# A change to a kernel

A Trainium2 kernel in raw Bass. Each change is traced through the code before it is run; then its result is given, and at the end why.

## The inputs

From the reference program:

~~~python
D_MODEL = 1024
BATCH = 1
SEQ = 512
DEPTH = 1
MLSTM_HEADS = 4
MLSTM_WIDTH = D_MODEL
MLSTM_VDIM = MLSTM_WIDTH // MLSTM_HEADS
MLSTM_QKDIM = MLSTM_VDIM // 2
MLSTM_CONV = 4
MLSTM_CHUNK = 64
S5_WIDTH = D_MODEL // 2
S5_GROUP = 16
S5_GROUPS = S5_WIDTH // S5_GROUP
S5_STATE = 64
S5_DT_MIN = 1e-3
S5_DT_MAX = 1e-1
FFN_HIDDEN = ((8 * D_MODEL // 3 + 127) // 128) * 128
FFN_CONV = 3
ALPHA = (2.0 * DEPTH) ** 0.25
BETA = (8.0 * DEPTH) ** -0.25
LN_EPS = 1e-5
IN_SIZES = (MLSTM_WIDTH, MLSTM_WIDTH, MLSTM_HEADS, MLSTM_HEADS, S5_WIDTH, D_MODEL, D_MODEL)
IN_WIDTH = sum(IN_SIZES)
IN_SPLITS = tuple(int(s) for s in np.cumsum(IN_SIZES)[:-1])
F_OFF = 2 * MLSTM_WIDTH + MLSTM_HEADS
_first_inputs = first_inputs
_narrow_inputs = first_inputs
D_MIX = D_MODEL
ATT_HEADS = 8
HEAD_DIM = 64
D_ATT = ATT_HEADS * HEAD_DIM
D_CONV = D_MIX - D_ATT
DILATED_PATTERNS = ((128, 1), (512, 4), (2048, 16))
ROPE_THETA = 500000.0
ROT_DIM = HEAD_DIM // 4
CONV_WIDTH = 31
def setup_inputs(seed=0):
    out = dict(first_inputs(seed))
    for name, value in second_inputs(seed + 1).items():
        if name != "x":
            out[name + "_2"] = value
    return out
def setup_inputs(seed=0):
    import zlib
    import numpy as np
    out = dict(_drawn_inputs(seed))
    spreads = {}
    factors = {'mem_2': 4.172,
     'norm_mix_g_2': 8.0,
     'conv_b_2': 8.0,
     'conv_ln_g_2': 8.0,
     'conv_ln_b_2': 8.0,
     'norm_x_g_2': 8.0,
     'norm_mem_g_2': 8.0,
     'w_xq_2': 4.916,
     'w_xk_2': 4.942,
     'w_xv_2': 3.941,
     'w_xo_2': 3.923,
     'norm_mlp_g_2': 37.452,
     'norm_final_g_2': 7.784}
    for name, (base, spread) in spreads.items():
        noise = np.random.default_rng([zlib.crc32(name.encode()), seed]).standard_normal(out[name].shape)
        drawn = base * np.exp(spread * noise) if base else spread * noise
        out[name] = __import__('jax').numpy.asarray(drawn.astype(out[name].dtype))
    for name, factor in factors.items():
        out[name] = (out[name] * factor).astype(out[name].dtype)
    return out
~~~

## The kernel

This version passes the check below. Parts that the changes do not touch are left out, as marked.

~~~python
import concourse.bass as bass
from concourse import mybir
from contextlib import ExitStack
import math
import numpy as np
F32 = mybir.dt.float32
F32R = mybir.dt.float32r
ALU = mybir.AluOpType
ACT = mybir.ActivationFunctionType
AX = mybir.AxisListType
P = 128
S = 512
TT = S // P
D = 1024
KD = D // P
H1 = 4
VD = D // H1
# ... lines 18 to 25 left out
LC = 8
NC = S // LC
# ... lines 28 to 37 left out
H2 = 8
HD2 = 64
DA = H2 * HD2
AT = DA // P
CW = 31
HALO = (CW - 1) // 2
NMEM = 256
MT = NMEM // P
# ... lines 46 to 50 left out
EPS = 1e-6
PATTERNS = ((128, 1), (512, 4), (2048, 16))
NEG = -1e30
# ... lines 54 to 72 left out
    def up(self, key=0):
        self.n += self.by
        if self.open:
            self.at[key] = self.n
        assert self.at[key] == self.n, key
        return self.sem, self.by
# ... lines 79 to 86 left out
    def up(self, key=0):
        return self.whole.up((self.name, key))
# ... lines 89 to 96 left out
    def wait_ge(self, sem, value):
        if self.seen.get(id(sem), 0) < value:
            self.seen[id(sem)] = value
            self.engine.wait_ge(sem, value)
    def step(self):
        self.n += 1
        return self.done, 1
    def settle(self):
        if self.n:
            self.wait_ge(self.done, self.n)
        return self.engine
def part_4(buf, a, b, c):
    return buf[:, 0:a * b * c].rearrange("p (a b c) -> p a b c", a=a, b=b)
def part(buf, at, *shape):
    n = 1
    for s_ in shape:
        n *= s_
    v = buf[:, at:at + n]
    if len(shape) == 2:
        return v.rearrange("p (a b) -> p a b", a=shape[0])
    if len(shape) == 3:
        return v.rearrange("p (a b c) -> p a b c", a=shape[0], b=shape[1])
    return v
def build(nc, io, out):
    with ExitStack() as ctx:
        def sem(name):
            return ctx.enter_context(nc.semaphore(name))
        def signal(name, order=None, by=1):
            return Signal(sem(name), order, by)
# ... lines 126 to 129 left out
        def products(name, *kinds):
            whole = signal(name)
            return [Stage(whole, kind) for kind in kinds]
        te, sc, ve, gp_, sy = nc.tensor, nc.scalar, nc.vector, nc.gpsimd, nc.sync
        pe, act, dve, pool, sp = (Waits(e, sem(f"{n}_step")) for n, e in (("pe", te), ("act", sc), ("dve", ve), ("pool", gp_), ("sp", sy)))
        banks = ctx.enter_context(nc.psum_tensor("banks", [P, 8 * 512], F32))[:, :]
        bank = [banks[:, 512 * i:512 * (i + 1)] for i in (0, 2, 4, 6, 1, 3, 5, 7)]
# ... lines 137 to 147 left out
        NRAW, NSPL, BW, NSCR = 3, 3, 1024, 3
        x_tok = place("x_tok", 0, [TT, D])
        h_hi = place("h_hi", 4096, [KD, S], F32R)
        h_lo = place("h_lo", 8192, [KD, S], F32R)
# ... lines 152 to 155 left out
        ident = place("ident", 21952, [P])
        ones = place("ones", 22080, [P])
        causal = place("causal", 22208, [P])
        scr = place("scr", 22336, [NSCR, 512])
        half = place("half", 23872, [4, KD])
        mod = place("mod", 23904, [4 * KD])
        stats = place("stats", 23936, [16, 6])
        sm = place("sm", 24032, [8, 16])
        aeT = place("aeT", 24160, [TT, 36])
        grow = place("grow", 24304, [D])[:, :]
        X = 25344
        mv = place("mv", X + 27824, [16, 2])
# ... lines 168 to 239 left out
        gp = [part(tmp_f, 1020 * i, S + 2) for i in range(2)]
        cv = [cv_t[:, i, :] for i in range(2)]
        aa = place("att_area", X + 2048, [23680])
# ... lines 243 to 257 stand in the diff
        xqT = place("xqT", X + 2048, [KD, S])
        xps_t = place("xps", X + 17408, [XH, TT, NMEM])
        xps = [xps_t[:, h] for h in range(XH)]
# ... lines 261 to 266 left out
        rel = place("rel", X + 16384, [4, S])
        squares = place("squares", X + 22528, [2 * TT, S])
        def col(name, i=0, n=1, p0=0, p1=P):
# ... lines 270 to 278 stand in the diff
        x_plus, x_minus, inv2 = sm[:, 5, 4:4 + TT], sm[:, 6, 4:4 + TT], sm[:, 5, 8:8 + TT]
        den_t = sm[:, 3, :].rearrange("p (t h) -> p t h", h=H1)
        def w_cols(w, kt, c, n=P):
            return w[0:kt * P, c:c + n].rearrange("(k p) c -> p k c", p=P), kt, n
# ... lines 283 to 288 left out
        def token_blocks(stage, w, r0, ncols, kt, order=None):
            ROWS[stage] = list(order or range(0, kt, 2))
            for c in range(ncols // 512):
                for g in ROWS[stage]:
                    BLOCKS[stage, c, g] = [w_rows(w, r0, c, g, min(2, kt - g))]
# ... lines 294 to 323 left out
            BLOCKS["fd1", c, g] = [w_rows(w_fd, FH * P, c, g, 2)]
        token_blocks("xv", io["w_xv_2"][0], 0, D, KD)
        for m in range(AT):
# ... lines 327 to 333 stand in the diff
            for m in range(half_ * UH, (half_ + 1) * UH):
                BLOCKS["u", m] = [w_cols(io["w_up_2"][0], KD, m * P)]
            if half_ == 0:
                token_blocks("ud0", io["w_down_2"][0], 0, D, UH)
# ... lines 338 to 340 left out
        ORDER = list(BLOCKS)
        INDEX = {key: i for i, key in enumerate(ORDER)}
        SLOT = {("mix", 0, 4): 9, ("mix", 0, 6): 10, ("mix", 1, 0): 11, ("mix", 1, 2): 12, ("mix", 1, 4): 3, ("mix", 1, 6): 4, ("fd1", 1, FH - 1): 5, ("fd1", 1, 8): 6, ("ud1", 1, UH - 4): 7, ("ud1", 1, UH - 2): 8}
        BEFORE, AHEAD, held, turn_ = {}, [], {}, 0
        for key in ORDER:
# ... lines 346 to 361 left out
        for n, (p_, kk) in enumerate(ADA_ORDER):
# ... lines 363 to 377 left out
        for r_, (key, parts) in enumerate(STREAM):
# ... lines 379 to 388 left out
        def slot_views(bufs, key):
            at, res = 0, []
            for _, a, b in BLOCKS[key]:
                res.append(bufs[SLOT[key]][:, at:at + a * b].rearrange("p (a b) -> p a b", a=a))
                at += a * b
# ... lines 394 to 400 stand in the diff
        s5_in = signal("s5_in", 7, 16)
        us_rows_out, us_chunks_in = signal("us_rows_out", US, 16), signal("us_chunks_in", LC, 16)
# ... lines 403 to 412 left out
        turned = signal("turned")
        ada_col = signal("ada_col_done")
# ... lines 415 to 421 stand in the diff
        lo_made = signal("w_lo_set", HALVES)
        qk_in = [signal(f"qk{i}_in", [(h, n) for h in (i, i + 2) for n in range(2)], 16) for i in range(2)]
# ... lines 424 to 450 left out
        h1_sv, h2_sv, cn_sv = stages("turned_biased", h1=range(0, KD, 2), h2=range(0, KD, 2), cn=AT)
# ... lines 452 to 454 left out
        mix_r, fd0_r, fd1_r, out_r, xo_r, ud0_r, ud1_r = stages("tile_taken", mix=TT, fd0=CTT, fd1=TT, out=CTT, xo=CTT, ud0=CTT, ud1=TTC)
# ... lines 456 to 481 left out
        mem_sq, mem_norm = stages("mem_normed", squares=MT, normed=MT)
        xk_out = signal("xk_out", KD)
# ... lines 484 to 499 stand in the diff
        cn_hs, cn_ls = signal("cn_hi_set", AT), signal("cn_lo_set", AT)
        xq_out = signal("xq_out", KD)
# ... lines 502 to 506 left out
        bank_at, freed, sums_free, taps_free = {}, [None] * 8, {}, []
        turn = {"acc": 0, "misc": 0}
        XV_BANKS = [(0, 4), (1, 5)]
        ring = {"acc": [0, 1, 2, 3], "misc": [4, 5, 6, 7]}
        def take(which, key, free):
            turn[which] = (turn[which] + 1) % len(ring[which])
            b = bank_at[key] = ring[which][turn[which]]
            if freed[b]:
                pe.wait_ge(*freed[b])
            freed[b] = free
            return bank[b]
        def at(hi, lo, i, t=None):
            s_ = slice(0, hi.shape[2]) if t is None else slice(t * P, (t + 1) * P)
            return hi[:, i, s_], lo[:, i, s_]
        def block(key, whole=True):
# ... lines 522 to 524 left out
        def product(key, ps, wv, kt, hi, lo, ready, i0=0, i1=None):
            half_ = kt // 2
            for first in range(i0, i1 or kt, half_):
# ... lines 528 to 536 left out
                for i in range(first, first + half_):
                    rh, _ = at(hi, lo, i)
                    last = te.matmul(ps, wv[1][:, i, :], rh, start=False, stop=(i == kt - 1))
            if i1 is None:
                last.then_inc(*gemm.up(key))
        def feature(key, hi, lo, ready, free, n=S):
# ... lines 543 to 556 left out
        def feature_pair(keys, hi, lo, ready, frees):
# ... lines 558 to 562 left out
            for i in range(KD):
                rh, rl = at(hi, lo, i)
                pe.wait_ge(*ready[i])
                for key, ps, wv in made:
                    te.matmul(ps[:, :], wv[0][:, i, :], rh, start=(i == 0), stop=False)
                    te.matmul(ps[:, :], wv[0][:, i, :], rl, start=False, stop=False)
                    last = te.matmul(ps[:, :], wv[1][:, i, :], rh, start=False, stop=(i == KD - 1))
                    if i == KD - 1:
                        last.then_inc(*gemm.up(key))
        def feature_pair_high(keys, hi, lo, ready, frees):
# ... lines 573 to 577 left out
            for i in range(KD):
                rh, rl = at(hi, lo, i)
                pe.wait_ge(*ready[i])
                for key, ps, wv in made:
# ... lines 582 to 584 left out
                    te.matmul(ps[:, :], wv[0][:, i, :], rl, start=False, stop=False)
            for key, ps, wv in made:
                for i in range(KD):
                    if i % (KD // 2) == 0:
# ... lines 589 to 595 stand in the diff
            (wv,) = block(key, False)
            halves = (0, 1) if gn > 1 else (1,)
            for i in range(gn):
                pe.wait_ge(*ready[g + i])
            for t, b in enumerate(banks):
# ... lines 601 to 607 left out
                for i in range(gn):
                    pe.wait_ge(*lo_made[key, halves[i]])
                    ah, _ = at(hi, lo, g + i, t)
                    last = te.matmul(bank[b][:, :], ah, wv[1][:, i, :], start=False, stop=g == g_last and i == gn - 1)
                if g == g_last:
                    last.then_inc(*tile_done.up((stage, c, t)))
# ... lines 614 to 619 stand in the diff
            for ts in tiles:
                for c, chain in enumerate(chains):
                    for n, (g, key, part_) in enumerate(chain):
                        wv = block(key)[part_]
                        for t in ts:
# ... lines 625 to 627 left out
                            for i in range(min(2, kt - g)):
                                pe.wait_ge(*ready[g + i])
# ... lines 630 to 632 left out
                                last = te.matmul(bank[b][:, :], al, wv[0][:, i, :], start=False, stop=n == len(chain) - 1 and g + i + 1 >= min(kt, g + 2))
# ... lines 634 to 641 left out
        def transpose(key, srcs, free, which="misc"):
            ps = take(which, key, free)
            for i, s_ in enumerate(srcs):
                last = te.transpose(ps[0:s_.shape[1], i * P:i * P + s_.shape[0]], s_, ident[0:s_.shape[0], 0:s_.shape[0]])
            last.then_inc(*turned.up(key))
# ... lines 647 to 654 left out
        def other_columns(part_):
            pe.wait_ge(*ada_sum[part_])
            for f in range(KD):
                last = te.matmul(bank[bank_at["ada", part_]][:, f:f + 1], ada_acc[part_][:, f * P:(f + 1) * P], ones[:, 0:1], start=False, stop=(f == KD - 1))
# ... lines 659 to 670 left out
        def tensor():
# ... lines 672 to 808 left out
            for h in range(H1):
# ... lines 810 to 818 left out
                W = WS[h % 2]
# ... lines 820 to 901 left out
            h3_ready = [h3_lo[i] for i in range(KD)]
# ... lines 903 to 907 left out
            for t in range(TT):
                pe.wait_ge(*r_diag_set[t])
                last = te.matmul(ps[:, t * P:(t + 1) * P], ones[:, :], r_diag[:, t, :], start=True, stop=True)
            last.then_inc(*r_mm.up())
            for m in range(1, AT):
                feature(("cg", m), h_hi, h_lo, h3_ready, cg_lin[m])
                feature(("cv", m), h_hi, h_lo, h3_ready, u_mul[m])
            def turn_rotated(n):
# ... lines 916 to 963 stand in the diff
                    pe.wait_ge(*taken[f_ // 4, TT - 1])
# ... lines 965 to 973 stand in the diff
                        turn_sums("h4", 0, out_r, h4_lo)
            turn["acc"] = 3
            h4_ready = [h4_lo[i] for i in range(KD)]
            feature_halves([("xq", 0), ("xq", 1)], x_hi, x_lo, h4_ready, [xq_out[0], xq_out[1]], lambda: turn_sums("h4", 4, out_r, h4_lo))
# ... lines 978 to 991 left out
            def x_values(h):
                for i in range(2):
# ... lines 994 to 996 left out
                    for j in range(MT):
                        last = te.matmul(ps[:, :], xv[:, j, (2 * h + i) * P:(2 * h + i + 1) * P], xpT[h % 2][:, j, :], start=(j == 0), stop=(j == MT - 1))
# ... lines 999 to 1036 left out
        def ps_of(key):
            return bank[bank_at[key]]
        made = {"hi": 0, "pool": 0}
        def high_ahead(*key):
            high_to(AHEAD[INDEX[key]])
# ... lines 1042 to 1059 left out
        def act_root(tag, n, at_, row):
            act.wait_ge(*var_set[tag])
            sc.activation(sm[:, row + 1, at_:at_ + n], sm[:, row, at_:at_ + n], ACT.Sqrt).then_inc(*root.up(tag))
# ... lines 1063 to 1073 left out
        def turn_biased(stage, f, hi, scale, bias, func, sv_sig, hi_sig, lo_sig, n=S):
            sv = scr[:, f % NSCR, 0:n]
            act.wait_ge(*turned[stage, f])
            if f >= NSCR:
                act.wait_ge(*lo_sig[f - NSCR])
            sc.activation(sv, ps_of((stage, f))[:, 0:n], func, bias=bias, scale=scale).then_inc(*sv_sig.up(f))
            act.wait_ge(*sv_sig[f])
            sc.activation(hi, sv, ACT.Copy).then_inc(*hi_sig.up(f))
# ... lines 1082 to 1090 left out
        def turn_plain(stage, f, hi, scale, hi_sig, n=S):
            act.wait_ge(*turned[stage, f])
            sc.activation(hi, ps_of((stage, f))[:, 0:n], ACT.Copy, scale=scale).then_inc(*hi_sig.up(f))
        def scalar():
# ... lines 1095 to 1237 left out
            def decays(h):
                W = WS[h % 2]
# ... lines 1240 to 1376 left out
            act.wait_ge(*turned["h3", KD - 1])
            sc.dma_start(rope, io["rope"]).then_inc(*band_in.up(0))
            sc.dma_start(band, io["band"]).then_inc(*band_in.up(1))
            high_ahead("cv", 0)
            act.wait_ge(*r_mm.all)
            sc.activation(r_row, ps_of("r_row")[:, :], ACT.Copy).then_inc(*r_row_out.up())
            for m in range(AT):
                high_ahead("cg", m)
# ... lines 1385 to 1439 stand in the diff
            for f in range(4, KD):
                turn_plain("h4", f, x_hi[:, f, :], col("g_x", f), h4_hi)
            act_root("w", TT, 0, 4)
            def x_queries(m):
                for m_ in (m, m + 1):
                    high_ahead("xq", m_)
                    act.wait_ge(*gemm["xq", m_])
                    sc.activation(xqT[:, m_, :], ps_of(("xq", m_))[:, :], ACT.Copy).then_inc(*xq_out.up(m_))
            def x_exps(h):
                act.wait_ge(*x_scaled.all)
                for t in range(TT):
                    act.wait_ge(*x_neg[h, t])
                    sc.activation(xps[h][:, t, :], ps_of(("xs", h, t))[:, 0:NMEM], ACT.Exp, bias=x_mx[h][:, t:t + 1], scale=x_plus[:, t:t + 1], accum_out=x_den[h][:, t:t + 1]).then_inc(*x_p.up((h, t)))
# ... lines 1453 to 1513 left out
        def low_part(hi_sig, f, lo, src, scale, hi, lo_sig):
            dve.wait_ge(*hi_sig[f])
            ve.scalar_tensor_tensor(lo, src, scale, hi.bitcast(F32), ALU.mult, ALU.subtract).then_inc(*lo_sig.up(f))
# ... lines 1517 to 1525 left out
        def variance(tag, at_, n, row, eps, rms):
            mean, var = mv[:, at_:at_ + n, 0], mv[:, at_:at_ + n, 1]
            v, t_ = sm[:, row, at_:at_ + n], sm[:, row + 2, at_:at_ + n]
            dve.settle()
            if rms:
                ve.scalar_tensor_tensor(t_, mean, 1.0, mean, ALU.mult, ALU.mult).then_inc(*dve.step())
                dve.settle().scalar_tensor_tensor(v, t_, eps, var, ALU.add, ALU.add).then_inc(*var_set.up(tag))
            elif n <= 2:
                for u in range(n):
                    ve.tensor_scalar(v[:, u:u + 1], var[:, u:u + 1], eps, var[:, u:u + 1], ALU.add, ALU.max).then_inc(*(var_set.up(tag) if u == n - 1 else dve.step()))
            else:
                ve.scalar_tensor_tensor(v, var, eps, var, ALU.add, ALU.max).then_inc(*var_set.up(tag))
# ... lines 1538 to 1556 left out
        def row_inverse(tag, at_, n, row, shift=False):
            v, y, t_ = (sm[:, row + i, at_:at_ + n] for i in range(3))
            if n <= 2:
                column_inverse(tag, v, y, t_, n, None if shift or tag not in scale_set.at else scale_set)
                if shift:
                    dve.settle()
                    for u in range(n):
                        ve.tensor_scalar(t_[:, u:u + 1], mv[:, at_ + u, 0:1], y[:, u:u + 1], -1.0, ALU.mult, ALU.mult).then_inc(*(scale_set.up(tag) if u == n - 1 else dve.step()))
            elif shift:
                inverse(tag, v, y, t_)
                dve.settle().scalar_tensor_tensor(t_, mv[:, at_:at_ + n, 0], -1.0, y, ALU.mult, ALU.mult).then_inc(*scale_set.up(tag))
            else:
                inverse(tag, v, y, t_, scale_set if tag in scale_set.at else None)
# ... lines 1570 to 1606 left out
        def add_gated(stage, c, t, scale, taken=None):
# ... lines 1608 to 1674 left out
        def vector():
# ... lines 1676 to 1856 left out
            def diagonals(h):
                W = WS[h % 2]
# ... lines 1859 to 1863 left out
            def weighted(h):
                W = WS[h % 2]
# ... lines 1866 to 2015 left out
            def some_taps(n):
                for _ in range(n):
                    key = next(taps, None)
                    if key is None:
                        return
                    f, j = key
                    w_, acc = col("conv_w", j * AT + f), bank[7][:, :]
                    if j == 0:
                        if f == 0:
                            dve.wait_ge(*taps_free[0])
                            dve.wait_ge(*up_zero.all)
                        else:
                            dve.wait_ge(*taps_done[f - 1])
                        dve.wait_ge(*u_mul[f])
                        ve.tensor_scalar(acc, upad[:, f, 0:S], w_, col("conv_b", f), ALU.mult, ALU.add).then_inc(*dve.step())
                    elif j < CW - 1:
                        dve.settle().scalar_tensor_tensor(acc, upad[:, f, j:j + S], w_, acc, ALU.mult, ALU.add).then_inc(*dve.step())
                    else:
                        dve.settle().scalar_tensor_tensor(cacc[:, f, :], upad[:, f, j:j + S], w_, acc, ALU.mult, ALU.add).then_inc(*taps_done.up(f))
# ... lines 2035 to 2045 left out
                ve.tensor_tensor(upad[:, m, HALO:HALO + S], scr[:, m % NSCR, :], ps_of(("cv", m))[:, :], ALU.mult).then_inc(*u_mul.up(m))
                some_taps(11)
            def rotate(c):
# ... lines 2049 to 2051 left out
                dve.wait_ge(*qkv_out[c, TT - 1])
# ... lines 2053 to 2055 left out
                ve.tensor_tensor(rt[:, 1], x2, sn, ALU.mult).then_inc(*dve.step())
                ve.tensor_tensor(rt[:, 2], x2, cs, ALU.mult).then_inc(*dve.step())
                ve.tensor_tensor(rt[:, 3], x1, sn, ALU.mult).then_inc(*dve.step())
# ... lines 2059 to 2111 stand in the diff
            dve.settle().tensor_scalar(x_minus, sm[:, 5, 0:TT], -XD ** -0.5, None, ALU.mult).then_inc(*dve.step())
            ve.tensor_scalar(x_plus, sm[:, 5, 0:TT], XD ** -0.5, None, ALU.mult).then_inc(*x_scaled.up())
            def x_maxima(h):
# ... lines 2115 to 2118 left out
            def x_normalise(h):
                dve.wait_ge(*x_p[h, TT - 1])
                ve.reciprocal(x_rd[h], x_den[h]).then_inc(*dve.step())
# ... lines 2122 to 2179 left out
        def pool_low_to(i):
            while made["pool"] <= min(i, len(ORDER) - 1):
                key = ORDER[made["pool"]]
                s_, n = SLOT[key], size(key)
                for n_, part_ in enumerate((slice(0, n // 2), slice(n // 2, n))):
                    pool.wait_ge(*hi_set[key, n_])
                    gp_.tensor_tensor(W_LO[s_][:, part_], raw[:, RAW_SLOT[key], part_], W_HI[s_][:, part_].bitcast(F32), ALU.subtract).then_inc(*lo_made.up((key, n_)))
                made["pool"] += 1
        def gpsimd():
# ... lines 2189 to 2192 left out
            gp_.memset(toep, 0.0).then_inc(*toep_zero.up())
# ... lines 2194 to 2197 left out
            gp_.memset(rows[:, 0:2, :], 0.0).then_inc(*rows_zero.up())
            gp_.memset(v_tok[:, :, :, VD:VD + 2], 1.0).then_inc(*v_ones.up())
            pool_low_to(INDEX["fg", 0] + 1)
            pool.wait_ge(*turned["h2", KD - 1])
            gp_.memset(gp[0][:, 0:2], 0.0).then_inc(*pool.step())
            gp_.memset(gp[1][:, 0:2], 0.0).then_inc(*gp_zero.up())
            pool_low_to(INDEX["cg", 0] + 1)
# ... lines 2205 to 2214 stand in the diff
                sp.wait_ge(*ada_col[1])
                for i, nm in enumerate(("s5_b_re", "s5_b_im")):
                    sy.dma_start((b_re, b_im)[i], io[nm][0].rearrange("g p c -> (g p) c").rearrange("(j p) c -> p j c", p=P)).then_inc(*s5_in.up(i))
                for i, nm in enumerate(("s5_c_re", "s5_c_im")):
                    for d_ in range(2):
                        sy.dma_start(c_nat[i][:, :, d_, :], io[nm][0].rearrange("g c p -> (g c) p").rearrange("(j p) s -> p j s", p=P)).then_inc(*s5_in.up(2 + 2 * i + d_))
                sy.dma_start(causal[:, :], io["causal"]).then_inc(*s5_in.up(6))
            for i, (dst, nm) in enumerate(((cols, "cols"), (ident, "ident"))):
                sy.dma_start(dst[:, :], io[nm]).then_inc(*const_in.up(i))
            sy.dma_start(iota, io["iota"][:, 0:NC]).then_inc(*const_in.up(2))
            for i in range(2):
                sy.dma_start(x_tok[:, 2 * i:2 * i + 2, :], io["x"][0, 2 * i * P:2 * (i + 1) * P].rearrange("(t p) d -> p t d", p=P)).then_inc(*x_in[i].up())
# ... lines 2227 to 2293 left out
def _constants():
    ident = np.eye(P, dtype=np.float32)
# ... lines 2296 to 2301 left out
    i, j = np.arange(S)[:, None], np.arange(S)[None, :]
    n = np.zeros((S, S), np.int64)
    for window, d in PATTERNS:
# ... lines 2305 to 2311 stand in the diff
    cs = np.stack([np.cos(ang), np.sin(ang)]).astype(np.float32)
    rope = np.ascontiguousarray(np.tile(cs, (1, 1, H2)).reshape(2, TT, P, H2 * 8).transpose(2, 0, 1, 3))
    return {"ident": ident, "causal": causal, "iota": iota, "sel": sel, "band": band, "rope": rope}
# ... lines 2315 to 2336 left out
    return np.ascontiguousarray(np.concatenate([parts[n] for n, _ in COLS], axis=1))
def kernel(**inputs):
# ... lines 2339 to 2346 left out
    arrays, io = {}, {}
# ... lines 2348 to 2350 left out
        io[n] = nc.dram_tensor(f"in_{n}", v.shape, _mybir.dt.from_np(v.dtype), kind="ExternalInput").ap()
# ... lines 2352 to 2355 left out
~~~

## The check

Each version is built for the chip and then run in the instruction-level simulator with its race detector on. The run must end, and the outputs must be finite and agree with the reference within bounds. A version can fail by a data race, a semaphore race, a deadlock, NaN or inf, wrong values, a read of memory that it has not written, or a refusal by the build. The simulator fills memory that was never written with NaN and refuses most reads of bytes that still belong to an earlier tile.

## Change 1, to the kernel above

~~~diff
--- before.py
+++ after.py
@@ -243,15 +243,16 @@
         qk_tok = [part(aa, 2048 * i, TT, DA) for i in range(2)]
         v2 = part(aa, 4096, TT, DA)
         kT = part(aa, 6144, AT, S)
-        qz = [part(aa, 8192 + 2048 * i, AT, S) for i in range(2)]
+        qT = part(aa, 8192, AT, S)
         rope = part(aa, 12288, 2, TT, H2 * 8)
         band = part(aa, 12800, TT, S)
         upad = part(aa, 14848, AT, S + 2 * HALO)
         cacc = part(aa, 17016, AT, S)
-        probs2 = [part(aa, 19064 + 2048 * i, TT, S) for i in range(2)]
         r_diag, r_row = part(aa, 19064, TT, P), aa[:, 23160:23160 + S]
+        probs4 = [[aa[:, at_ + S * i:at_ + S * (i + 1)] for i in range(TT)] for at_ in (19064, 21112, 10240)]
+        probs4.append([grow[:, 0:S], grow[:, S:2 * S], aa[:, 12288:12288 + S], r_row])
         rt = scr[:, 0:2, :].rearrange("p a b -> p (a b)").rearrange("p (n t h c) -> p n t h c", n=4, t=TT, h=H2)
-        probT, o_tok = qk_tok[1], qk_tok[0]
+        probT = [qk_tok[1], qk_tok[0]]
         c_tok = part(aa, 14848, TT, DA)
         x_hi = place("x_hi", X + 6144, [KD, S], F32R)
         x_lo = place("x_lo", X + 10240, [KD, S], F32R)
@@ -270,9 +271,14 @@
             at = COL_AT[name] + i
             return cols[p0:p1, at:at + n]
         c_act = sm[:, 7, 0:KD]
-        mx2 = [sm[:, i, 0:TT] for i in range(2)]
-        den2 = [sm[:, 2 + i, 0:TT] for i in range(2)]
-        rd2 = sm[:, 4, 0:TT]
+        def pair_at(h, i):
+            return 8 * (h // 2 % 2) + 2 * i + h % 2
+        def att_mx(h, i):
+            return sm[:, 0, pair_at(h, i):pair_at(h, i) + 1]
+        def att_den(h, i, n=1):
+            return sm[:, 1, pair_at(h, i):pair_at(h, i) + n]
+        def att_rd(h, i, n=1):
+            return sm[:, 2, pair_at(h, i):pair_at(h, i) + n]
         x_mx = [sm[:, h % 2, 4 * (h // 2):4 * (h // 2) + TT] for h in range(XH)]
         x_den = [sm[:, 2 + h % 2, 4 * (h // 2):4 * (h // 2) + TT] for h in range(XH)]
         x_rd = [sm[:, 7, TT * h:TT * (h + 1)] for h in range(XH)]
@@ -327,7 +333,7 @@
             BLOCKS["cg", m] = [w_cols(w_in2, KD, 4 * DA + m * P)]
             BLOCKS["cv", m] = [w_cols(w_in2, KD, 3 * DA + m * P)]
         token_blocks("qkv", w_in2, 0, 3 * DA, KD)
-        token_blocks("out", io["w_out_2"][0], 0, D, KD, (4, 6, 0, 2))
+        token_blocks("out", io["w_out_2"][0], 0, D, KD)
         feature_blocks("xq", io["w_xq_2"][0], 0, KD)
         token_blocks("xo", io["w_xo_2"][0], 0, D, KD)
         for half_ in range(2):
@@ -394,7 +400,8 @@
             return res
         TAGS = ["x", "hd0", "hd1", "hd2", "hd3", "mem", "m0", "m0n", "m1", "m1n", "m2", "m2n", "f0", "f1", "f", "cv", "w", "c", "z0", "z1", "z2"]
         HI = [(h, i) for h in range(H1) for i in range(TT)]
-        H2I = [(h, i) for h in range(H2) for i in range(TT)]
+        H2I = [(2 * p_ + s_, i) for p_ in range(AT) for i in range(TT) for s_ in range(2)]
+        TURNED_BY_DVE = [(h, j) for h, j in H2I if h % 2 and j % 2]
         CTT = [(c, t) for c in range(2) for t in range(TT)]
         TTC = [(c, t) for t in range(TT) for c in range(2)]
         const_in = signal("const_in", 3, 16)
@@ -415,7 +422,7 @@
         ada_row = signal("ada_row_done")
         s5_w, s5_y, s5_k = products("s5_products_done", "inputs", "outputs", "kernel")
         qk_mm, bc_mm, kq_mm, hv_mm = products("head_products_done", "qk", "decay_rows", "kq", "values")
-        r_mm, at_s, at_v = products("att_products_done", "r_row", "scores", "values")
+        r_mm, at_s, at_v, at_r = products("att_products_done", "r_row", "scores", "values", "rd_rows")
         xs_mm, xv_mm = products("x_products_done", "scores", "values")
         HALVES = [(key, n) for key in ORDER for n in range(2)]
         hi_set = signal("w_hi_set", HALVES)
@@ -484,16 +491,19 @@
         gp_zero = signal("gp_zero", 1)
         fg_out, f_cv, f_gelu, fv_mul = (signal(n, FT) for n in ("fg_out", "f_conv", "f_gelu", "fv_mul"))
         xv_out = signal("xv_out", [(c, t) for c in range(2) for t in range(MT)])
-        qz_zero, up_zero = signal("qz_zero", 1), signal("upad_zero", 1)
+        up_zero = signal("upad_zero", 1)
         r_diag_set, r_row_out = signal("r_diag_set", TT), signal("r_row_out", 1)
         cg_lin, cg_out, cv_lin, u_mul = (signal(n, AT) for n in ("cg_lin", "cg_out", "cv_lin", "u_mul"))
         qkv_out = signal("qkv_out", [(c, t) for c in range(3) for t in range(TT)])
         roped = signal("roped", 2)
         taps_done = signal("taps_done", AT)
         q_out, k_out = signal("q_out", AT), signal("k_out", AT)
-        at_max, at_neg, at_p = (signal(n, H2I) for n in ("att_max", "att_neg", "att_p"))
-        pT_out = signal("pT_out", H2I)
-        o_out = signal("o_out", H2)
+        at_max, at_p = (signal(n, H2I) for n in ("att_max", "att_p"))
+        pT_act = signal("pT_out_by_act", [k_ for k_ in H2I if k_ not in TURNED_BY_DVE])
+        pT_dve = signal("pT_out_by_dve", TURNED_BY_DVE)
+        pT_out = {k_: (pT_dve if k_ in TURNED_BY_DVE else pT_act)[k_] for k_ in H2I}
+        at_norm = signal("att_rd_and_normed", [(n, p_) for p_ in range(AT) for n in ("rd", "normed")])
+        rd_row_out = signal("rd_row_out", AT)
         o_hs, o_ls = signal("o_hi_set", AT), signal("o_lo_set", AT)
         ct_out = signal("ct_out", TT)
         cn_set = signal("conv_normed", TT)
@@ -589,7 +599,7 @@
                         pe.wait_ge(*lo_made[key, i // (KD // 2)])
                     last = te.matmul(ps[:, :], wv[1][:, i, :], at(hi, lo, i)[0], start=False, stop=(i == KD - 1))
                 last.then_inc(*gemm.up(key))
-        def token(key, kt, hi, lo, ready, free, banks=(0, 1, 2, 3)):
+        def token(key, kt, hi, lo, ready, free, banks=(0, 1, 2, 3), between=None):
             stage, c, g = key
             g_first, g_last = (ROWS[stage][0], ROWS[stage][-1]) if stage in ROWS else (0, None)
             gn = min(2, kt - g)
@@ -614,6 +624,8 @@
                     freed[b] = free(c, t)
                 elif t == len(banks) - 1:
                     last.then_inc(*gemm.up(key))
+                if between:
+                    between(t)
             if g == g_last:
                 gemm.at[key] = None
         def tail(stage, kt, chains, hi, lo, ready, free, tiles=((0,), (1,), (2,), (3,))):
@@ -916,48 +928,60 @@
                 pe.wait_ge(*roped[n])
                 for f in range(AT):
                     transpose(("rot", n, f), [qk_tok[n][:, t, f * P:(f + 1) * P] for t in range(TT)], (q_out, k_out)[n][f])
-            def att_scores(h):
+            def att_scores(p_, i, which="score"):
+                for h in (2 * p_, 2 * p_ + 1):
+                    r0 = 64 * (h % 2)
+                    ps = take(which, ("as", h, i), at_max[h, i])
+                    pe.wait_ge(*q_out.all)
+                    pe.wait_ge(*k_out.all)
+                    te.matmul(ps[:, :], qT[r0:r0 + 64, p_, i * P:(i + 1) * P], kT[r0:r0 + 64, p_, :], start=True, stop=True, tile_position=(r0, 0)).then_inc(*at_s.up((h, i)))
+            def turn_probs(p_, j):
+                for h in (2 * p_, 2 * p_ + 1):
+                    pe.wait_ge(*at_p[h, TT - 1])
+                    transpose(("p", h, j), [probs4[h % 4][i][:, j * P:(j + 1) * P] for i in range(TT)], pT_out[h, j], "turn")
+            def att_values(p_, j):
+                ps = take("value", ("av", p_), at_norm["normed", p_]) if j == 0 else bank[bank_at["av", p_]]
+                pe.wait_ge(*qkv_out.all)
+                for h in (2 * p_, 2 * p_ + 1):
+                    r0 = 64 * (h % 2)
+                    pe.wait_ge(*pT_out[h, j])
+                    last = te.matmul(ps[r0:r0 + 64, :], v2[:, j, h * 64:(h + 1) * 64], probT[h % 2][:, j, :], start=(j == 0), stop=(j == TT - 1), tile_position=(0, r0))
+                last.then_inc(*at_v.up((p_, j)))
+            def rd_rows(p_):
+                ps = take("turn", ("rd", p_), rd_row_out[p_])
+                pe.wait_ge(*at_norm["rd", p_])
                 for i in range(TT):
-                    ps = take("misc", ("as", h, i), at_max[h, i])
-                    pe.wait_ge(*k_out.all)
-                    te.matmul(ps[:, :], qz[h % 2][:, h // 2, i * P:(i + 1) * P], kT[:, h // 2, :], start=True, stop=True).then_inc(*at_s.up((h, i)))
-            def turn_output(f):
-                pe.wait_ge(*o_out[2 * f + 1])
-                transpose(("o", f), [o_tok[:, t, f * P:(f + 1) * P] for t in range(TT)], o_ls[f])
+                    for h in (2 * p_, 2 * p_ + 1):
+                        r0 = 64 * (h % 2)
+                        last = te.matmul(ps[r0:r0 + 64, i * P:(i + 1) * P], att_rd(h, i).broadcast_to([P, 64]), ident[:, :], start=True, stop=True, tile_position=(0, r0))
+                last.then_inc(*at_r.up(p_))
+            def turn_conv():
+                pe.wait_ge(*taps_done.all)
+                for t in range(TT):
+                    transpose(("ct", t), [cacc[:, f, t * P:(t + 1) * P] for f in range(AT)], ct_out[t], "turn")
+            def turn_conv_normed():
+                pe.wait_ge(*cn_set.all)
+                for f in range(AT):
+                    transpose(("cn", f), [c_tok[:, t, f * P:(f + 1) * P] for t in range(TT)], cn_sv[f], "turn")
+            BETWEEN = {}
+            BETWEEN[2, 2] = lambda t: turn_rotated(1) if t == 0 else att_scores(0, 0, "misc") if t == 3 else None
+            BETWEEN[2, 4] = lambda t: att_scores(0, t + 1, "misc") if t < 3 else None
             for c in range(3):
                 for g in range(0, KD, 2):
-                    token(("qkv", c, g), KD, h_hi, h_lo, h3_ready, lambda c, t: qkv_out[c, t])
-                    if (c, g) == (2, 0):
+                    token(("qkv", c, g), KD, h_hi, h_lo, h3_ready, lambda c, t: qkv_out[c, t], between=BETWEEN.get((c, g)))
+                    if (c, g) == (1, 4):
                         turn_rotated(0)
-                    if (c, g) == (2, 2):
-                        turn_rotated(1)
-                    if (c, g) == (2, 4):
-                        att_scores(0)
-            ring["misc"], turn["misc"] = [0, 1, 2, 3, 4, 5, 6], 3
-            for h in range(H2):
-                pe.wait_ge(*at_p[h, TT - 1])
+            ring.update(score=[0, 1, 2, 3], turn=[4, 5], value=[6])
+            turn.update(score=3, turn=1, value=0)
+            for p_ in range(AT):
                 for j in range(TT):
-                    transpose(("p", h, j), [probs2[h % 2][:, i, j * P:(j + 1) * P] for i in range(TT)], pT_out[h, j])
-                if h + 1 < H2:
-                    att_scores(h + 1)
-                if h % 2 == 0 and h > 0:
-                    turn_output(h // 2 - 1)
-                ps = take("misc", ("av", h), o_out[h])
-                pe.wait_ge(*qkv_out.all)
-                pe.wait_ge(*pT_out[h, TT - 1])
-                for t in range(TT):
-                    for j in range(TT):
-                        last = te.matmul(ps[:, t * 64:(t + 1) * 64], probT[:, j, t * P:(t + 1) * P], v2[:, j, h * 64:(h + 1) * 64], start=(j == 0), stop=(j == TT - 1))
-                last.then_inc(*at_v.up(h))
-                if h == 3:
-                    pe.wait_ge(*taps_done.all)
-                    for t in range(TT):
-                        transpose(("ct", t), [cacc[:, f, t * P:(t + 1) * P] for f in range(AT)], ct_out[t])
-                if h == 5:
-                    pe.wait_ge(*cn_set.all)
-                    for f in range(AT):
-                        transpose(("cn", f), [c_tok[:, t, f * P:(f + 1) * P] for t in range(TT)], cn_sv[f])
-            ring["misc"], turn["misc"] = [4, 5, 6], 2
+                    if p_ + 1 < AT:
+                        att_scores(p_ + 1, j)
+                    turn_probs(p_, j)
+                    if j > 0:
+                        att_values(p_, j - 1)
+                rd_rows(p_)
+                att_values(p_, TT - 1)
             cat_ready = [o_ls[i] for i in range(AT)] + [cn_ls[i] for i in range(AT)]
             def turn_sums(stage, f, taken, free):
                 for f_ in range(f, f + 4):
@@ -965,9 +989,9 @@
                     transpose((stage, f_), [x_tok[:, t, f_ * P:(f_ + 1) * P] for t in range(TT)], free[f_])
             for c in range(2):
                 for g in ROWS["out"]:
-                    token(("out", c, g), KD, h_hi, h_lo, cat_ready, lambda c, t: out_r[c, t])
-                    if (c, g) == (0, 6):
-                        turn_output(AT - 1)
+                    token(("out", c, g), KD, h_hi, h_lo, cat_ready, lambda c, t: out_r[c, t], between=(lambda t: turn_conv() if t == 2 else None) if (c, g) == (0, 0) else None)
+                    if (c, g) == (0, 2):
+                        turn_conv_normed()
                         freed[7] = taps_done[AT - 1]
                         ring["misc"], turn["misc"] = [4, 5, 6, 7], 3
                     if (c, g) == (1, 6):
@@ -1385,55 +1409,68 @@
                 act.wait_ge(*cg_lin[m])
                 sc.activation(scr[:, m % NSCR, :], scr[:, m % NSCR, :], ACT.Sigmoid).then_inc(*cg_out.up(m))
                 high_ahead("cv", m)
-            def exps(h):
-                for i in range(TT):
-                    act.wait_ge(*at_neg[h, i])
-                    p_ = probs2[h % 2][:, i, :]
-                    sc.activation(p_, p_, ACT.Exp, bias=mx2[h % 2][:, i:i + 1], scale=HD2 ** -0.5, accum_out=den2[h % 2][:, i:i + 1]).then_inc(*at_p.up((h, i)))
+            def exps(p_, i):
+                for h in (2 * p_, 2 * p_ + 1):
+                    x = probs4[h % 4][i]
+                    act.wait_ge(*at_max[h, i])
+                    sc.activation(x, x, ACT.Exp, bias=att_mx(h, i), scale=-1.0, accum_out=att_den(h, i)).then_inc(*at_p.up((h, i)))
+            def probs_out(p_, j):
+                for h in (2 * p_, 2 * p_ + 1):
+                    if (h, j) not in TURNED_BY_DVE:
+                        act.wait_ge(*turned["p", h, j])
+                        if p_ > 0:
+                            act.wait_ge(*at_v[p_ - 1, j])
+                        sc.activation(probT[h % 2][:, j, :], ps_of(("p", h, j))[:, :], ACT.Copy).then_inc(*pT_act.up((h, j)))
+            def rd_row(p_):
+                act.wait_ge(*at_r[p_])
+                if p_ >= 2:
+                    act.wait_ge(*o_ls[p_ - 2])
+                sc.activation(scr[:, p_ % 2, :], ps_of(("rd", p_))[:, :], ACT.Copy).then_inc(*rd_row_out.up(p_))
+            def values_hi(p_):
+                act.wait_ge(*at_norm["normed", p_])
+                sc.activation(h_hi[:, p_, :], scr[:, p_ % 2, :], ACT.Copy).then_inc(*o_hs.up(p_))
             for c in range(3):
                 for g in range(0, KD, 2):
-                    high_ahead("qkv", c, g)
+                    if (c, g) == (2, KD - 2):
+                        for i in range(TT):
+                            exps(0, i)
+                    else:
+                        high_ahead("qkv", c, g)
+                    if (c, g) == (1, KD - 2):
+                        for f in range(AT):
+                            act.wait_ge(*turned["rot", 0, f])
+                            sc.activation(qT[:, f, :], ps_of(("rot", 0, f))[:, :], ACT.Copy, scale=-HD2 ** -0.5).then_inc(*q_out.up(f))
                     if g == KD - 2:
-                        if c == 2:
-                            exps(0)
                         for t in range(TT):
                             act.wait_ge(*tile_done["qkv", c, t])
                             dst = v2[:, t, :] if c == 2 else qk_tok[c][:, t, :]
                             sc.activation(dst, bank[t][:, :], ACT.Copy, scale=sm[:, 5, t:t + 1]).then_inc(*qkv_out.up((c, t)))
                     if (c, g) == (2, 0):
-                        act.wait_ge(*qz_zero.all)
-                        for f in range(AT):
-                            act.wait_ge(*turned["rot", 0, f])
-                            b = ps_of(("rot", 0, f))
-                            sc.activation(qz[0][0:64, f, :], b[0:64, :], ACT.Copy).then_inc(*act.step())
-                            sc.activation(qz[1][64:P, f, :], b[64:P, :], ACT.Copy).then_inc(*q_out.up(f))
-                    if (c, g) == (2, 2):
                         for f in range(AT):
                             act.wait_ge(*turned["rot", 1, f])
                             sc.activation(kT[:, f, :], ps_of(("rot", 1, f))[:, :], ACT.Copy).then_inc(*k_out.up(f))
-            for h in range(H2):
+            for p_ in range(AT):
                 for j in range(TT):
-                    act.wait_ge(*turned["p", h, j])
-                    if h > 0:
-                        act.wait_ge(*at_v[h - 1])
-                    sc.activation(probT[:, j, :], ps_of(("p", h, j))[:, :], ACT.Copy).then_inc(*pT_out.up((h, j)))
-                if h + 1 < H2:
-                    exps(h + 1)
-                if h % 2 == 0 and h > 0:
-                    turn_plain("o", h // 2 - 1, h_hi[:, h // 2 - 1, :], 1.0, o_hs)
-                if h == 3:
-                    for t in range(TT):
-                        act.wait_ge(*turned["ct", t])
-                        sc.activation(c_tok[:, t, :], ps_of(("ct", t))[:, :], ACT.Copy).then_inc(*ct_out.up(t))
-                    act_root("cv", TT, 0, 5)
-                if h == 5:
-                    for f in range(AT):
-                        turn_biased("cn", f, h_hi[:, AT + f, :], col("cln_g", f), col("cln_b", f), ACT.Silu, cn_sv, cn_hs, cn_ls)
+                    probs_out(p_, j)
+                    if p_ + 1 < AT:
+                        exps(p_ + 1, j)
+                    if j == 0 and p_ > 0:
+                        values_hi(p_ - 1)
+                    if j == 0 and p_ == AT - 1:
+                        high_ahead("qkv", 2, KD - 2)
+                rd_row(p_)
+            values_hi(AT - 1)
+            for t in range(TT):
+                act.wait_ge(*turned["ct", t])
+                sc.activation(c_tok[:, t, :], ps_of(("ct", t))[:, :], ACT.Copy).then_inc(*ct_out.up(t))
+            high_ahead("out", 0, 0)
+            act_root("cv", TT, 0, 5)
+            act.wait_ge(*o_ls.all)
+            for f in range(AT):
+                turn_biased("cn", f, h_hi[:, AT + f, :], col("cln_g", f), col("cln_b", f), ACT.Silu, cn_sv, cn_hs, cn_ls)
             for c in range(2):
                 for g in ROWS["out"]:
                     high_ahead("out", c, g)
-                    if (c, g) == (0, 6):
-                        turn_plain("o", AT - 1, h_hi[:, AT - 1, :], 1.0, o_hs)
                     if (c, g) == (1, 6):
                         for f in range(4):
                             turn_plain("h4", f, x_hi[:, f, :], col("g_x", f), h4_hi)
@@ -2059,53 +2096,60 @@
                 dve.settle().tensor_tensor(x1, rt[:, 0], rt[:, 1], ALU.subtract).then_inc(*dve.step())
                 ve.tensor_tensor(x2, rt[:, 2], rt[:, 3], ALU.add).then_inc(*roped.up(c))
             dve.wait_ge(*band_in.all)
-            some_taps(28)
+            some_taps(15)
             rotate(0)
-            some_taps(12)
+            some_taps(22)
             rotate(1)
-            some_taps(20)
-            def maxima(h):
-                probs, mx = probs2[h % 2], mx2[h % 2]
-                if h >= 2:
-                    dve.wait_ge(*turned["p", h - 2, TT - 1])
-                for i in range(TT):
+            some_taps(7)
+            def maxima(p_, i):
+                for h in (2 * p_, 2 * p_ + 1):
+                    if p_ >= 2:
+                        dve.wait_ge(*turned["p", h - 4, TT - 1])
                     dve.wait_ge(*at_s[h, i])
-                    ve.tensor_tensor_reduce(probs[:, i, :], ps_of(("as", h, i))[:, :], band[:, i, :], 1.0, NEG, ALU.add, ALU.max, mx[:, i:i + 1]).then_inc(*at_max.up((h, i)))
-                    dve.wait_ge(*at_max[h, i])
-                    ve.tensor_scalar(mx[:, i:i + 1], mx[:, i:i + 1], -HD2 ** -0.5, None, ALU.mult).then_inc(*at_neg.up((h, i)))
-            def turn_output(f):
-                low_part(o_hs, f, h_lo[:, f, :], ps_of(("o", f))[:, :], 1.0, h_hi[:, f, :], o_ls)
-            maxima(0)
-            some_taps(10)
-            for h in range(H2):
-                if h + 1 < H2:
-                    maxima(h + 1)
-                if h % 2 == 0 and h > 0:
-                    turn_output(h // 2 - 1)
-                dve.wait_ge(*at_p[h, TT - 1])
-                if h > 0:
-                    dve.wait_ge(*o_out[h - 1])
-                ve.reciprocal(rd2, den2[h % 2]).then_inc(*dve.step())
-                dve.settle()
-                dve.wait_ge(*at_v[h])
-                ve.tensor_tensor(o_tok[:, :, h * 64:(h + 1) * 64], ps_of(("av", h))[:, 0:TT * 64].rearrange("p (t c) -> p t c", t=TT), rd2.unsqueeze(2).broadcast_to([P, TT, 64]), ALU.mult).then_inc(*o_out.up(h))
-                some_taps(4)
-                if h == 3:
-                    for t in range(TT):
-                        dve.wait_ge(*ct_out[t])
-                        ve.bn_stats(stats[:, t, :], c_tok[:, t, :]).then_inc(*dve.step())
-                    dve.settle()
-                    for t in range(TT):
-                        ve.bn_aggr(mv[:, t, :], stats[:, t, :]).then_inc(*dve.step())
-                    variance("cv", 0, TT, 5, EPS, False)
-                    row_inverse("cv", 0, TT, 5)
-                    dve.settle()
-                    for t in range(TT):
-                        ve.tensor_scalar(c_tok[:, t, :], c_tok[:, t, :], mv[:, t, 0:1], sm[:, 6, t:t + 1], ALU.subtract, ALU.mult).then_inc(*cn_set.up(t))
-                if h == 5:
-                    for f in range(AT):
-                        low_part(cn_hs, f, h_lo[:, AT + f, :], scr[:, f % NSCR, :], 1.0, h_hi[:, AT + f, :], cn_ls)
-            turn_output(AT - 1)
+                    ve.tensor_tensor_reduce(probs4[h % 4][i], ps_of(("as", h, i))[:, :], band[:, i, :], 1.0, -NEG, ALU.add, ALU.min, att_mx(h, i)).then_inc(*at_max.up((h, i)))
+            def probs_out(p_, j):
+                for h in (2 * p_, 2 * p_ + 1):
+                    if (h, j) in TURNED_BY_DVE:
+                        dve.wait_ge(*turned["p", h, j])
+                        if p_ > 0:
+                            dve.wait_ge(*at_v[p_ - 1, j])
+                        ve.tensor_copy(probT[h % 2][:, j, :], ps_of(("p", h, j))[:, :]).then_inc(*pT_dve.up((h, j)))
+            def reciprocals(p_):
+                dve.wait_ge(*at_p[2 * p_ + 1, TT - 1])
+                ve.reciprocal(att_rd(2 * p_, 0, 2 * TT), att_den(2 * p_, 0, 2 * TT)).then_inc(*at_norm.up(("rd", p_)))
+            def normalise(p_):
+                dve.wait_ge(*at_v[p_, TT - 1])
+                dve.wait_ge(*rd_row_out[p_])
+                ve.tensor_tensor(scr[:, p_ % 2, :], ps_of(("av", p_))[:, :], scr[:, p_ % 2, :], ALU.mult).then_inc(*at_norm.up(("normed", p_)))
+            for i in range(TT):
+                maxima(0, i)
+                some_taps(1)
+            reciprocals(0)
+            some_taps(4)
+            for p_ in range(AT):
+                for j in range(TT):
+                    if p_ + 1 < AT:
+                        maxima(p_ + 1, j)
+                    probs_out(p_, j)
+                    some_taps(2 if j == TT - 1 or p_ == AT - 1 else 1)
+                if p_ == AT - 1:
+                    some_taps(AT * CW)
+                normalise(p_)
+                if p_ + 1 < AT:
+                    reciprocals(p_ + 1)
+            for t in range(TT):
+                dve.wait_ge(*ct_out[t])
+                ve.bn_stats(stats[:, t, :], c_tok[:, t, :]).then_inc(*dve.step())
+            dve.settle()
+            for t in range(TT):
+                ve.bn_aggr(mv[:, t, :], stats[:, t, :]).then_inc(*dve.step())
+            variance("cv", 0, TT, 5, EPS, False)
+            row_inverse("cv", 0, TT, 5)
+            dve.settle()
+            for t in range(TT):
+                ve.tensor_scalar(c_tok[:, t, :], c_tok[:, t, :], mv[:, t, 0:1], sm[:, 6, t:t + 1], ALU.subtract, ALU.mult).then_inc(*cn_set.up(t))
+            for f in range(AT):
+                low_part(cn_hs, f, h_lo[:, AT + f, :], scr[:, f % NSCR, :], 1.0, h_hi[:, AT + f, :], cn_ls)
             sums("out", (h4_hi, h4_lo, "h4"), x_hi, x_lo, "g_x", out_r)
             row_variance("w", 0, TT, 4, EPS, True)
             row_inverse("w", 0, TT, 4)
@@ -2205,10 +2249,14 @@
             pool.wait_ge(*turned["h3", KD - 1])
             gp_.memset(upad[:, :, 0:HALO], 0.0).then_inc(*pool.step())
             gp_.memset(upad[:, :, HALO + S:S + 2 * HALO], 0.0).then_inc(*up_zero.up())
-            pool_low_to(INDEX["qkv", 0, 0])
-            pool.wait_ge(*lo_made[("qkv", 0, 0), 1])
-            gp_.memset(qz[0][64:P, :, :], 0.0).then_inc(*pool.step())
-            pool.settle().memset(qz[1][0:64, :, :], 0.0).then_inc(*qz_zero.up())
+            def values_lo(p_):
+                pool.wait_ge(*o_hs[p_])
+                gp_.tensor_tensor(h_lo[:, p_, :], scr[:, p_ % 2, :], h_hi[:, p_, :].bitcast(F32), ALU.subtract).then_inc(*o_ls.up(p_))
+            pool_low_to(INDEX["out", 0, 0])
+            for p_ in range(AT - 1):
+                values_lo(p_)
+            pool_low_to(INDEX["out", 0, 2])
+            values_lo(AT - 1)
             pool_low_to(len(ORDER))
         def sync():
             def s5_matrices():
@@ -2305,7 +2353,7 @@
         half = window // (2 * d)
         n += ((i - j) % d == 0) & (np.abs(i - j) // d <= half)
     bias = np.where(n > 0, np.log(np.maximum(n, 1)) * HD2 ** 0.5, NEG).astype(np.float32)
-    band = np.ascontiguousarray(bias.reshape(TT, P, S).transpose(1, 0, 2))
+    band = np.ascontiguousarray((-HD2 ** -0.5 * bias).astype(np.float32).reshape(TT, P, S).transpose(1, 0, 2))
     rot = HD2 // 4
     freqs = np.float32(500000.0) ** (-np.arange(0, rot, 2, dtype=np.float32) / np.float32(rot))
     ang = np.arange(S, dtype=np.float32)[:, None] * freqs[None, :].astype(np.float32)
~~~

### Trace

1. Hunks in order.
 - Buffers: `qz` becomes `qT` (att_area 8192..10239); `probs2` becomes `probs4` at 19064, 21112 and 10240, plus a fourth set in `grow`, 12288 (`rope`) and `r_row`; `probT` becomes a pair.
 - `sm` rows 0, 1, 2 hold mx, den and rd under `pair_at`.
 - The "out" row order becomes 0, 2, 4, 6.
 - `H2I` is re-ordered and `TURNED_BY_DVE` is added. Signals `qz_zero`, `at_neg`, `o_out` go; `pT_act`/`pT_dve`, `at_norm`, `rd_row_out`, `at_r` come.
 - `token` gains `between`.
 - Tensor queue: scores as 64-row tiles, values as 64-column tiles, `rd_rows`, new rings score [0..3], turn [4,5], value [6].
 - Scalar, vector and pool queues are rewritten to match. The host band is scaled by -HD2**-0.5.

2. Does the sign change hold? `qT` carries `scale=-HD2 ** -0.5` and the band carries the same factor, so PSUM plus band is x = -(s + bias)/8. `ALU.min` from `-NEG` = 1e30 gives -max. The exponential is exp(-x + min) = exp(z - max). Masked entries are +1.25e29, so exp gives 0, finite. Closed by `bias=att_mx(h, i), scale=-1.0`.

3. Shapes. Scores: `qT[r0:r0+64, p_, i*P..]` is K=64, M=128; `kT` gives N=512, one bank. Values: `v2[:, j, h*64..]` K=128, M=64; `probT` [128 keys, 512 queries]; output partitions r0..r0+63, matching the feature layout of `h_hi[:, p_]`. In `rd_rows` the stationary is rd broadcast over 64 columns against the identity, so each output row holds rd[q]. The start partitions are 0 and 64, agreeing with `tile_position`.

4. Do two tiles share a bank wrongly? The two score heads use different row tiles, and the Trainium skill says row tiles may not share a bank at once; each head calls `take` separately, so the banks differ. The two value heads share bank 6 as column tiles on disjoint quadrants. Their `start=(j == 0)` flags clear only their own quadrants by the skill's PSUM page, so j=1..3 accumulate correctly. `rd_rows` sets start on every slice, but nothing accumulates there.

5. Signal orders. `H2I` runs pair, i, head: (0,0),(1,0),(0,1),(1,1)... `maxima(p_, i)` and `exps(p_, i)` loop the same way. `pT_act` and `pT_dve` filter the same order. `at_norm` is rd0, normed0, rd1, ...; DVE issues `reciprocals(0)`, then `normalise(0)`, `reciprocals(1)`. All agree.

6. Banks. After the qkv stage, banks 0..3 carry `qkv_out[2, t]` in `freed`, so the first score takes wait for ACT's v copy. Turn: p=0, j=0 takes 4 and 5; after eight takes `rd_rows(0)` takes 4; next h=2 takes 5 and h=3 takes 4, waiting `rd_row_out[0]`. Value: bank 6 at p waits `at_norm["normed", p-1]`. Bank 7 is in no new ring, so the tap accumulator is safe until `freed[7] = taps_done[AT - 1]`.

7. Probability buffers. Pair 2 reuses pair 0's: `dve.wait_ge(*turned["p", h - 4, TT - 1])` covers all four transposes of that head. Pairs 1 and 3 write 12288..12799 after DVE's own `rotate` reads of `rope`, and 23160.. after `r_row`'s use in the gated products. 10240..12287 was `qz[1]`, now free; `x_lo` reaches it only after the out stage. `r_diag` at 19064 is overwritten only after an `at_s` wait, later on PE than `r_mm`. The users of `grow` are in left-out lines; the name fits the gate row of the first block, not settled here.

8. Statistic columns. `pair_at(2p,0)` is 0 or 8, and eight contiguous columns fit 16. `maxima(2)` overwrites mx after `turned`, itself after `at_p`. `exps(2)` overwrites den after `at_max[4,0]`, issued by DVE after `reciprocals(0)`. `reciprocals(2)` follows `normalise(1)`, hence `rd_row_out[0]` and PE's read. Closed.

9. `scr` slots 0 and 1. `rt` is finished before `rd_row(0)` through `at_norm["rd",0]`. `rd_row(2)` overwrites slot 0, read by ACT's own `values_hi(0)` and by Pool; `act.wait_ge(*o_ls[p_ - 2])` closes the latter. The conv part reuses them after `act.wait_ge(*o_ls.all)`. `normalise` has one PSUM input and one SBUF input, legal on VectorE; Pool's `values_lo` touches SBUF only.

10. Is the rotation early enough, without a cycle? PE transposes q after token (1,4); the fourth misc take waits `q_out[0]`, which ACT issues in its (1,6) trip. K is transposed inside token (2,2) at t=0; ACT waits for it in trip (2,0), having run `high_ahead("qkv", 2, 0)`. That needs (2,2)'s high part to be made by then. Three split slots (`NSPL` = 3) suggest two blocks ahead, but the AHEAD lines are left out.

11. The sharpest question: ACT now skips `high_ahead("qkv", 2, 6)` until p_=3. Token (2,6) needs its high part before ACT's `tile_done` wait, and Pool's `pool_low_to(INDEX["out", 0, 0])` precedes `values_lo(0)`, which `rd_row(2)` awaits. With two blocks ahead, the call for (2,4) reaches ("out",0,0), and both close: it waits for the slot of (2,2), whose increment precedes `between(3)`. Then the p_=3 call makes ("out",0,2), which Pool needs before `values_lo(3)`; `o_ls.all` comes later on ACT. No cycle.

12. Attention cycle at p=1: PE `turn_probs(1,0)` needs `at_p[3,3]`, issued in ACT's p=0, j=3 trip, which needs only `turned["p",0..1,3]` and `at_max`. `att_values(1,0)` needs normed 0, from DVE after `at_v[0,3]` and `rd_row_out[0]`. `values_hi(0)` in ACT's p=1 waits the same. At p=3 DVE first runs `some_taps(AT * CW)`, which ends when the iterator is empty, then `normalise(3)`. All progress.

13. Out stage. Rows 0 and 2 need `o_ls`, rows 4 and 6 `cn_ls`. `turn_conv` at t=2 needs `taps_done.all`, which DVE issues before `normalise(3)`; its third take waits `ct_out[0]`, issued by ACT after `values_hi(3)`. `c_tok` overlays `upad`, written only after the transposes that followed the last tap. `turn_conv_normed` comes after token (0,2), whose weights are made before ACT waits for `turned["cn", 0]`. Row 5 of `sm` is rewritten after ACT's v copies, through `ct_out`.

14. No printed line shows a fault. The riskiest new access is the reuse of `scr[:, p_ % 2]` across ACT, DVE and Pool, closed by `act.wait_ge(*o_ls[p_ - 2])`; the remaining doubts are the unseen lookahead and the users of `grow`. The forecast is a pass.

Verdict before the run: it passes the check (chance of passing: 80 in 100).

### Result

The version passed the check.

## Why change 1 passed

A near version was refused by the build:

~~~text
AssertionError: matmul: the stationary operand (lhsT) lowers to [[128, 128], [1, 2], [0, 64]], which must be a [K, M] pattern with exactly one free dimension (got 3 dims including the partition dim); slice or rearrange lhsT so its free dims merge (the compiler back end: "RHS AP can only have one free dimension")
  line 2399, in kernel: build(nc, io, out)
  line 2332, in build: tensor()
  line 981, in tensor: rd_rows(p_)
  line 954, in rd_rows: last = te.matmul(ps[:, i * P:(i + 1) * P], att_rd(2 * p_, i, 2).unsqueeze(2).broadcast_to([P, 2, 64]), ident[:, :], start=True, stop=True)
~~~

From that version to this one:

~~~diff
--- before.py
+++ after.py
@@ -952,5 +952,7 @@
                 pe.wait_ge(*at_norm["rd", p_])
                 for i in range(TT):
-                    last = te.matmul(ps[:, i * P:(i + 1) * P], att_rd(2 * p_, i, 2).unsqueeze(2).broadcast_to([P, 2, 64]), ident[:, :], start=True, stop=True)
+                    for h in (2 * p_, 2 * p_ + 1):
+                        r0 = 64 * (h % 2)
+                        last = te.matmul(ps[r0:r0 + 64, i * P:(i + 1) * P], att_rd(h, i).broadcast_to([P, 64]), ident[:, :], start=True, stop=True, tile_position=(0, r0))
                 last.then_inc(*at_r.up(p_))
             def turn_conv():
~~~

The place that most easily broke is the stationary operand of `rd_rows`. The near version put both heads of a pair into one matmul with `att_rd(2 * p_, i, 2).unsqueeze(2).broadcast_to([P, 2, 64])`. That pattern lowers to [[128, 128], [1, 2], [0, 64]]: a step of 1 over two heads and a step of 0 over 64 copies cannot merge, so two free dimensions remain. The builder stops at that line; its message states the rule: lhsT must be a [K, M] pattern with exactly one free dimension.

The passing version loops over the heads and gives each matmul `att_rd(h, i).broadcast_to([P, 64])`, one step-0 free dimension of 64. Two facts keep the split right. Each head writes `ps[r0:r0 + 64, i * P:(i + 1) * P]` with `tile_position=(0, r0)`, so the output's start partition, 0 or 64, is the column tile, as the Trainium skill's TensorE page requires. Both heads' `start=True` clear bits only in their own quadrants, and nothing accumulates in that bank, so the eight matmuls leave one another's data intact.

The order around it holds by `pe.wait_ge(*at_norm["rd", p_])` before and `last.then_inc(*at_r.up(p_))` after the last matmul; the skill says matmuls complete in program order.

On a chip. No chip run of this version is shown, and a pass in the simulator leaves that open.

The trace in hindsight. The forecast was right. Step 3 describes the deciding operand, "rd broadcast over 64 columns against the identity", and its tile position, but never asks whether the pattern has one free dimension, the rule on which the near version was refused. Step 4 covers the bank sharing. One false detail, in step 12: ACT's p=0, j=3 trip is said to need `turned["p",0..1,3]`, but head 1 at j=3 is in `TURNED_BY_DVE`, so ACT's `probs_out` skips it and waits only for head 0's transpose; the conclusion that there is no cycle stands. Steps 7, 10 and 11 rest partly on left-out lines (users of `grow`, AHEAD); the pass settles those doubts for the simulator only.

To carry over. When a per-row scalar is broadcast into a matmul's stationary operand, write out its lowered pattern and check that exactly one free dimension remains; where two heads need different scalars, check one matmul per head, with the output's start partition matching the column tile.
